# A change to a kernel

A Trainium2 kernel in Tile for eight cores. Each change is traced through the code before it is run; then its result is given, and at the end why.

## The inputs

From the reference program:

~~~python
D_MODEL = 2048
BATCH = 1
SEQ = 256
DEPTH = 2
N_A = DEPTH // 2
N_B = DEPTH - N_A
POOL_WINDOWS = (2, 4, 8, 16)
N_POOL_GROUPS = len(POOL_WINDOWS)
POOL_GROUP = D_MODEL // N_POOL_GROUPS
N_DIFF_HEADS = D_MODEL // 256
DIFF_HEAD_DIM = D_MODEL // N_DIFF_HEADS // 2
V_HEAD_DIM = 2 * DIFF_HEAD_DIM
ROT_DIM = DIFF_HEAD_DIM // 4
ROPE_THETA = 500000.0
Q_BLOCK = 128
D_FF = -(-8 * D_MODEL // (3 * 256)) * 256
EPS = 1e-6
kernel_name = "yoco_pool_diffattn_hybrid"
_drawn_inputs = setup_float32
def setup_float32(seed: int = 0) -> dict:
    key = jax.random.key(0)
    ks = jax.random.split(key, 20)
    f32 = jnp.float32
    D = D_MODEL
    def gain(k, shape):
        return 1.0 + 0.05 * jax.random.normal(k, shape, f32)
    return {
        "x": jax.random.normal(ks[0], (BATCH, SEQ, D), f32),
        "norm_mix_pre": gain(ks[1], (DEPTH, D)),
        "norm_mix_post": gain(ks[2], (DEPTH, D)),
        "norm_ffn_pre": gain(ks[3], (DEPTH, D)),
        "norm_ffn_post": gain(ks[4], (DEPTH, D)),
        "w_pool": jax.random.normal(ks[5], (N_A, N_POOL_GROUPS, POOL_GROUP, POOL_GROUP), f32) * POOL_GROUP ** -0.5,
        "pool_scale": 1.0 + 0.1 * jax.random.normal(ks[6], (N_A, D), f32),
        "kv_norm": gain(ks[7], (D,)),
        "w_kv": jax.random.normal(ks[8], (D, 2 * D), f32) * D ** -0.5,
        "w_q": jax.random.normal(ks[9], (N_B, D, D), f32) * D ** -0.5,
        "lambda_q1": 0.1 * jax.random.normal(ks[10], (N_B, DIFF_HEAD_DIM), f32),
        "lambda_k1": 0.1 * jax.random.normal(ks[11], (N_B, DIFF_HEAD_DIM), f32),
        "lambda_q2": 0.1 * jax.random.normal(ks[12], (N_B, DIFF_HEAD_DIM), f32),
        "lambda_k2": 0.1 * jax.random.normal(ks[13], (N_B, DIFF_HEAD_DIM), f32),
        "subln_gain": gain(ks[14], (N_B, V_HEAD_DIM)),
        "w_o": jax.random.normal(ks[15], (N_B, D, D), f32) * D ** -0.5,
        "w_ffn_gate": jax.random.normal(ks[16], (DEPTH, D, D_FF), f32) * D ** -0.5,
        "w_ffn_up": jax.random.normal(ks[17], (DEPTH, D, D_FF), f32) * D ** -0.5,
        "w_ffn_down": jax.random.normal(ks[18], (DEPTH, D_FF, D), f32) * D_FF ** -0.5,
    }
def setup_float32(seed=0):
    import zlib
    import numpy as np
    out = dict(_drawn_inputs(seed))
    spreads = {}
    factors = {}
    for name, (base, spread) in spreads.items():
        noise = np.random.default_rng([zlib.crc32(name.encode()), seed]).standard_normal(out[name].shape)
        drawn = base * np.exp(spread * noise) if base else spread * noise
        out[name] = __import__('jax').numpy.asarray(drawn.astype(out[name].dtype))
    for name, factor in factors.items():
        out[name] = (out[name] * factor).astype(out[name].dtype)
    return out
def setup_inputs():
    return {k: jnp.asarray(v).astype(jnp.bfloat16) for k, v in setup_float32(0).items()}
~~~

## The kernel

This version passes the check below. Parts that the changes do not touch are left out, as marked.

~~~python
import math
from contextlib import ExitStack
import ml_dtypes
import numpy as np
import concourse.bass as bass
from concourse import mybir
from concourse.replica_groups import CoreAddress, get_dma_mask_from_physical, logical_to_physical_core_id
BF = mybir.dt.bfloat16
F32 = mybir.dt.float32
I32 = mybir.dt.int32
AF = mybir.ActivationFunctionType
ALU = mybir.AluOpType
AX = mybir.AxisListType
D = 2048
# ... lines 15 to 20 left out
LAMBDA_INIT = 0.8 - 0.6 * math.exp(-0.3)
# ... lines 22 to 76 left out
def routes(arm):
    key = (arm.node_id_4 % 2, arm.logical % 128)
    if key not in _ROUTES:
# ... lines 80 to 93 left out
class Order:
    def __init__(self):
        self.now = 0.0
        self.events = {}
        self.tasks = []
        self.free = {"g": [0, 1, 2, 3, 4, 5], "y": [0], "st": [0]}
    def add(self, prio, gen):
        self.tasks.append({"prio": prio, "at": 0.0, "event": None, "bank": None, "gen": gen, "give": None})
    def drive(self, gen):
        give = None
        while True:
            try:
                step = gen.send(give)
            except StopIteration:
                return
            give = self.free[step[1]].pop(0) if step[0] == "acq" else None
            if step[0] == "rel":
# ... lines 111 to 116 stand in the diff
                return False
            t["at"], t["event"] = max(t["at"], self.events[t["event"]]), None
        return t["bank"] is None or bool(self.free[t["bank"]])
    def run(self):
        while self.tasks:
            ready = [t for t in self.tasks if self.ready(t)]
            assert ready, [(t["event"], t["bank"]) for t in self.tasks]
# ... lines 124 to 127 left out
            t = min(due, key=lambda t: t["prio"])
            if t["bank"] is not None:
                t["give"], t["bank"] = self.free[t["bank"]].pop(0), None
            give, t["give"] = t["give"], None
            try:
                step = t["gen"].send(give)
# ... lines 134 to 149 left out
def kernel(tc, ins, outs):
    nc = tc.nc
    pid = nc.sync.partition_id()
    bfc_d = nc.inline_tensor(_bf_consts().astype(ml_dtypes.bfloat16), name="bfc")
    f32c_d = nc.inline_tensor(_f32_consts(), name="f32c")
    ptab_d = nc.inline_tensor(_pool_tables().astype(ml_dtypes.bfloat16), name="ptab")
    with ExitStack() as st:
        const = st.enter_context(tc.sbuf_pool(name="const", bufs=1))
        wpool = st.enter_context(tc.sbuf_pool(name="wts", bufs=1))
        work = st.enter_context(tc.sbuf_pool(name="work", bufs=1))
        psum = st.enter_context(tc.psum_pool(name="psum", bufs=1))
        hb = [const.tile([128, 8, 256], BF, name=f"hb{h}") for h in range(2)]
        rin = [const.tile([128, 2048], BF, name=f"rin{h}") for h in range(2)]
        cc = st.enter_context(
            tc.collective(
                replica_groups=GROUPS,
                shared_outs=[b[:] for b in (*hb, *rin)],
                sems=NSEM,
            )
        )
        sems = iter(cc.sems)
        st.enter_context(tc.manual_schedule())
# ... lines 172 to 178 stand in the diff
class Kernel:
    def __init__(self, tc, ins, outs, pid, const, wpool, work, psum, hb, rin, cc, sems, bfc_d, f32c_d, ptab_d):
        self.__dict__.update(locals())
        self.nc = tc.nc
        self.last_pe = None
        self.inc = 16
    def mm(self, out, lhsT, rhs, start, stop, **kw):
        self.last_pe = self.nc.tensor.matmul(out, lhsT=lhsT, rhs=rhs, start=start, stop=stop, **kw)
    def bank(self, cls):
        i = yield ("acq", cls)
        tag = f"{cls}{i}"
        return self.psum.tile([128, 512], F32, name=tag, tag=tag, bufs=1), ("rel", cls, i)
    def wt(self, shape, dt, name, tag=None, bufs=1):
        return self.work.tile(shape, dt, name=name, tag=tag or name, bufs=bufs)
    def rsqrt(self, out, ms, tmp, scale=1.0):
        p = ms.shape[0]
        self.nc.scalar.activation(tmp, ms, AF.Ln, bias=self.eps[0:p, :], scale=scale)
        self.nc.scalar.activation(out, tmp, AF.Exp, scale=-0.5)
    def load(self, out, in_, after=None):
        d = self.nc.sync.dma_start(out=out, in_=in_)
        if after is not None:
            self.tc.add_manual_dep(
                d.ins, after.ins.name,
# ... lines 202 to 208 stand in the diff
                if only0 and d:
                    dst = bass.Dst(None, rid=rid, pnc=pnc, write_sem=sem.sem)
                    tell.append(bass.RemoteDMATransfer(dma_engine_mask=mask, srcs=[], dsts=[dst]))
# ... lines 212 to 229 stand in the diff
    def arrive(self, key):
        sem, ap = self.pending.pop(key)
# ... lines 232 to 238 stand in the diff
        sA = nc.s_assert_within(
            nc.sync.snap((pid > 0) * (pid * 16 - 16)), 0, 96,
            skip_runtime_bounds_check_because="pid is in 0..7, so the start is 0 or 16 * (pid - 1)",
        )
        self.load(self.xo[0:32, :], ins["x"][0, bass.ds(sA, 32), :])
        self.load(self.xo[32:64, :], ins["x"][0, bass.ds(pid * 16 + 112, 32), :])
        self.load(self.ptab[:], self.ptab_d[bass.ds(pid * 64, 64), :])
        g1t = const.tile([128, 128], BF, name="g1t")
        bfc = const.tile([128, 1552], BF, name="bfc_s")
# ... lines 248 to 259 stand in the diff
        self.ident, self.sel16, self.rot = bfc[:, 0:128], bfc[:, 128:144], bfc[:, 144:272]
        self.mask = bfc[:, 272:400]
        self.cosT, self.sinT = f32c[:, 0:256], f32c[:, 256:512]
        self.wp = []
        for g in range(4):
            t = self.sm()
            self.load(t[:].rearrange("p (k n) -> p k n", k=4), ins["w_pool"][0, g, :, :].rearrange("(k p) n -> p k n", p=128))
            self.wp.append(t[:].rearrange("p (k n) -> p k n", k=4))
        self.gu = {0: [None] * 8, 1: [None] * 8}
        self.wd = {}
        self.wdz = const.tile([128, 2, 2048], BF, name="wdz")
        self.load_gu(0, 0)
        self.load_gu(0, 1)
        self.eps = const.tile([128, 1], F32, name="eps")
        self.ones = const.tile([128, 128], F32, name="ones")
        self.blk = const.tile([128, 128], F32, name="blk")
        self.acts = [const.tile([128, 6, 128], BF, name=f"act{h}") for h in range(2)]
        nc.vector.memset(self.eps[:], EPS)
        nc.vector.memset(self.ones[:], 1.0 / D)
        for a in self.acts:
            nc.gpsimd.memset(a[0:64, 0, :], 0.0)
# ... lines 281 to 289 stand in the diff
    def setup_late(self):
        nc, const, ins = self.nc, self.const, self.ins
        nc.gpsimd.dma_start(out=self.bfc[:, 144:1552], in_=self.bfc_d[:, 144:1552])
        nc.gpsimd.dma_start(out=self.f32c[:], in_=self.f32c_d[:, :])
        for j in range(8):
# ... lines 295 to 327 stand in the diff
            self.load(self.wdz[64:128, l, :], self.ins["w_ffn_down"][l, 0:64, :], after)
        self.wd[l, c] = t
    def loads(self):
        ins, pid = self.ins, self.pid
        q = ins["w_q"][0, :, :].rearrange("(k p) n -> p k n", p=128)
        k = ins["w_kv"][:, bass.ds(pid * 256, 256)].rearrange("(k p) n -> p k n", p=128)
        v = ins["w_kv"][:, bass.ds(pid * 256 + 2048, 256)].rearrange("(k p) n -> p k n", p=128)
        self.wqkv = {}
        for half in range(2):
            for n, src, g in (("q", q, self.gain("mix_pre", 1)), ("k", k, self.gain("kv")), ("v", v, self.gain("kv"))):
                t = self.sm()
                t3 = t[:].rearrange("p (k n) -> p k n", k=8)
                self.load(t3, src[:, 8 * half : 8 * half + 8, :], self.last_pe)
                self.wqkv[n, half] = (t3, g[:, 8 * half : 8 * half + 8])
                yield ("lat", 1800)
# ... lines 343 to 350 left out
        for kp in range(8):
            self.load_gu(1, kp, self.last_pe)
            yield ("set", "gu1_%d" % kp, 5000)
            yield ("lat", 3000)
        for c in range(4):
            self.load_wd(1, c, self.last_pe)
            yield ("set", "wd1_%d" % c, 5000)
            yield ("lat", 3000)
    def scale_weights(self):
        for half in range(2):
            for n in "qkv":
                yield ("wait", "w%s%d" % (n, half))
                t3, g = self.wqkv[n, half]
                for k in range(8):
                    self.nc.vector.tensor_scalar(t3[:, k, :], t3[:, k, :], g[:, k : k + 1], None, ALU.mult)
                    if k % 2:
                        yield ("lat", 300)
                yield ("set", "s%s%d" % (n, half), 100)
# ... lines 369 to 376 stand in the diff
            op0=ALU.mult, op1=ALU.add, accum_out=ssq[:, 1:2],
        )
        nc.vector.tensor_tensor(ssq[:, 2:3], ssq[:, 0:1], ssq[:, 1:2], ALU.add)
        r0 = const.tile([64, 2], F32, name="r0")
        self.rsqrt(r0[:, 0:1], ssq[:, 2:3], r0[:, 1:2], scale=1.0 / D)
# ... lines 382 to 387 stand in the diff
                k = 8 * b + kk
                self.mm(ps[:, 64 * kk : 64 * kk + 64], xo[:, 128 * k : 128 * k + 128], pv[:, k // 4, :], True, True)
            pr = ps[:].rearrange("p (k c) -> p k c", k=8)
            nc.vector.tensor_tensor(
                mixT[:, 8 * b : 8 * b + 8, :], pr[:, :, 0:32],
                self.gain("mix_pre", 0)[:, 8 * b : 8 * b + 8].unsqueeze(2).to_broadcast([128, 8, 32]), ALU.mult,
            )
            for h in range(2):
# ... lines 396 to 402 stand in the diff
            for f in range(4 * g, 4 * g + 4):
                for c4 in range(4):
                    self.mm(
                        ps[:, 32 * f : 32 * f + 32], self.wp[g][:, c4, 128 * (f % 4) : 128 * (f % 4) + 128],
                        mixT[:, 4 * g + c4, :], c4 == 0, c4 == 3,
                    )
            nc.vector.tensor_tensor(
# ... lines 410 to 423 stand in the diff
        nc.scalar.copy(self.sxx[h][:], p[:, 0:16])
        yield rel
        if g_pre is not None:
            nc.vector.tensor_tensor(v3(self.xgp[h][:]), x3, g_pre.unsqueeze(2).to_broadcast([128, 16, 16]), ALU.mult)
# ... lines 428 to 438 stand in the diff
        for c in range(4):
            ks = slice(4 * c, 4 * c + 4)
            if pool:
                yield ("wait", "yp%d" % c)
                yc = self.yp[:, ks, 16 * h : 16 * h + 16]
            else:
                yield ("wait", key + str(c))
                if y is None:
                    y, yrel = yield from self.bank("y")
                self.arrive(key + str(c))
                for k in range(4 * c, 4 * c + 4):
                    self.mm(y[:, 16 * k : 16 * k + 16], self.rin[h][:, 128 * k : 128 * k + 128], self.sel16, True, True)
# ... lines 451 to 457 stand in the diff
                return g[:, ks].unsqueeze(2).to_broadcast([128, 4, 16])
            nc.vector.tensor_tensor(yg3[:, ks, :], yc, bc(g_post), ALU.mult)
            nc.scalar.activation(S4[:, 0, ks, :], yc, AF.Square)
            nc.vector.tensor_tensor(S4[:, 2, ks, :], x3[:, ks, :], yg3[:, ks, :], ALU.mult)
            nc.scalar.activation(S4[:, 1, ks, :], yg3[:, ks, :], AF.Square)
            nc.vector.tensor_reduce(
                rd[:, c, :].rearrange("p (s t) -> p s t", s=3), S4[:, :, ks, :].rearrange("p s k t -> p s t k"), AX.X, ALU.add
            )
            if g_pre is not None:
                nc.vector.tensor_tensor(ygp3[:, ks, :], yg3[:, ks, :], bc(g_pre), ALU.mult)
        if y is not None:
            yield yrel
# ... lines 470 to 479 stand in the diff
        nc.vector.tensor_tensor(a[:], a[:], r1[:], ALU.mult)
        nc.vector.tensor_tensor(a[:], a[:], self.sxx[h][:], ALU.add)
        self.rsqrt(r2[:], a[:], tmp[:])
# ... lines 483 to 499 stand in the diff
            nc.vector.tensor_tensor(self.xT[h][:], self.xT[h][:], yg[:], ALU.add)
        else:
            nc.vector.tensor_copy(self.xT[h][:], t[:])
        yield ("set", "x_" + out_key, 400)
        if next_pre != "final":
            yield ("lat", 600)
            yield from self.prep(h, next_pre)
# ... lines 507 to 511 left out
    def hview(self, h, k):
        return self.hb[h][:, :, 16 * k : 16 * k + 16]
    def gu_evac(self, h, bi, p, s):
        nc, a = self.nc, self.acts[h]
        p3 = p[:].rearrange("p (b t) -> p b t", t=128)
        lo, hi = slice(0, 64), slice(64, 128)
        if bi == 2:
            nc.vector.tensor_tensor(a[:, 3:6, :], s[:, 3:6, :], p3[:, 0:3, :], ALU.mult)
# ... lines 520 to 528 stand in the diff
            nc.vector.tensor_tensor(s[hi, 5, :], p3[lo, 0, :], e[lo, 0, :], ALU.mult)
            nc.vector.tensor_tensor(a[hi, 0, :], s[hi, 0, :], p3[hi, 0, :], ALU.mult)
        else:
            nc.vector.tensor_tensor(s[lo, 4:6, :], p3[hi, 0:2, :], e[hi, 0:2, :], ALU.mult)
            nc.vector.tensor_tensor(s[hi, 3:5, :], p3[lo, 0:2, :], e[lo, 0:2, :], ALU.mult)
            nc.vector.tensor_tensor(a[:, 1:3, :], s[:, 1:3, :], p3[:, 2:4, :], ALU.mult)
    def gu_mm(self, l, h, p, bi, k, start, stop):
        t = self.gu[l][k // 2]
        for j, o in enumerate(self.BANKS[bi]):
            self.mm(
                p[:, 128 * j : 128 * j + 128], t[:, k % 2, o : o + 128], self.hview(h, k), start and j == 0, stop,
# ... lines 540 to 546 stand in the diff
        for grp in groups:
            for k0, k1 in phases:
                if grp[0] == 0:
                    for i, (a, b) in enumerate(AG_PIECES):
                        if i == arrived and a < k1:
                            yield ("wait", in_key + str(i))
                            self.arrive(in_key + str(i))
                            arrived += 1
                for kp in range(k0 // 2, k1 // 2):
                    yield ("wait", "gu%d_%d" % (l, kp))
                for bi in grp:
                    if banks[bi] is None:
                        banks[bi], rels[bi] = yield from self.bank("g")
                    n = len(self.BANKS[bi])
                    for j, o in enumerate(self.BANKS[bi]):
                        for k in range(k0, k1):
                            t = self.gu[l][k // 2]
                            self.mm(
# ... lines 565 to 567 left out
                        yield ("pe", (k1 - k0) * MM)
# ... lines 569 to 571 left out
        yield ("lat", 900)
        for c in range(4):
            yield ("wait", "wd%d_%d" % (l, c))
            p, rel = yield from self.bank("g")
            for kc in range(6):
                w = self.wd[l, c][:, kc - 1, :] if kc else self.wdz[:, l, 512 * c : 512 * c + 512]
# ... lines 578 to 584 stand in the diff
                nc_op = self.nc.scalar.copy(d[:], p[:])
            yield rel
            self.send_a2a(h, d, c, out_key + str(c))
            yield ("set", out_key + str(c), 3800)
    def attention(self, h, in_key, out_key):
        nc = self.nc
        nk = h + 1
        yield ("wait", in_key + "0")
        p, prel = yield from self.bank("g")
        pvv, vrel = yield from self.bank("g")
        for i, (k0, k1) in enumerate(AG_PIECES):
            yield ("wait", in_key + str(i))
            self.arrive(in_key + str(i))
            for n, dst, o in (("q", p, 0), ("k", p, 256), ("v", pvv, 0)):
                if i in (0, 2):
                    yield ("wait", "s%s%d" % (n, k0 // 8))
                w = self.wqkv[n, k0 // 8][0]
                for j in range(2):
                    for k in range(k0, k1):
                        self.mm(
                            dst[:, o + 128 * j : o + 128 * j + 128], w[:, k % 8, 128 * j : 128 * j + 128], self.hview(h, k),
# ... lines 606 to 614 stand in the diff
        self.mm(pr[:], self.rot, qs[:], True, True)
# ... lines 616 to 628 stand in the diff
        nc.scalar.copy(self.vt[h][:], pvv[:, 256:512])
        yield prel
        yield vrel
        yield rrel
        yield ("lat", 2100)
        ps, rel = yield from self.bank("g")
        s3 = ps[:].rearrange("p (j k) -> p j k", j=2)[:, :, 0 : 128 * nk]
        for j in range(2):
# ... lines 637 to 658 stand in the diff
        yield ("lat", 2300 + 500 * nk)
        pt, rel = yield from self.bank("g")
# ... lines 661 to 667 stand in the diff
        po, rel = yield from self.bank("g")
        for c in range(2):
            for b in range(nk):
                self.mm(
                    po[:, 128 * c : 128 * c + 128], self.vt[b][:, 128 * c : 128 * c + 128], aT[:, 128 * b : 128 * b + 128],
# ... lines 673 to 682 stand in the diff
        pq, rel = yield from self.bank("g")
# ... lines 684 to 690 stand in the diff
        for c in range(4):
            pd, rel = yield from self.bank("g")
# ... lines 693 to 699 stand in the diff
                nc.scalar.activation(d[:], pd[:], AF.Copy, scale=ro[:, 0:1])
            yield rel
            self.send_a2a(h, d, c, out_key + str(c))
            yield ("set", out_key + str(c), 3800)
# ... lines 704 to 710 stand in the diff
        for u in range(2):
            nc.vector.tensor_copy(xz[:, u, :].rearrange("p (j c) -> p j c", c=144)[:, :, 0:16], x4[:, u, :, :])
        yield ("lat", 2500)
        p, rel = yield from self.bank("y")
        for u in range(2):
            for j in range(8):
                self.mm(
                    p[:, 128 * u : 128 * u + 128], xz[:, u, 128 * j : 128 * j + 128], self.ident, j == 0, j == 7,
                )
            yield ("pe", 8 * MM)
        nc.scalar.copy(self.xtk[h][:], p[:, 0:256])
        yield rel
    def final(self, h, key):
        nc = self.nc
        yield ("wait", key + "0")
        p, rel = yield from self.bank("y")
        shift = self.bfc[:, 528:1552].rearrange("p (j m) -> p j m", j=8)
        for c in range(4):
            yield ("wait", key + str(c))
            self.arrive(key + str(c))
# ... lines 731 to 740 stand in the diff
        pm, rel = yield from self.bank("st")
        self.mm(pm[:, 0:1], self.blk[:], fs[:], True, True)
        yield ("pe", 200)
        r = self.wt([128, 2], F32, "fr")
        self.rsqrt(r[:, 0:1], pm[:, 0:1], r[:, 1:2])
        yield rel
# ... lines 747 to 753 stand in the diff
            eng = nc.sync if j % 2 else nc.scalar
            eng.dma_start(out=dst, in_=self.hb[h][16 * j : 16 * j + 16, :, :])
    def build(self):
        self.xtk = {}
        self.kT = self.const.tile([128, 2, 256], BF, name="kT")
        self.vt = [self.const.tile([128, 256], BF, name=f"vt{h}") for h in range(2)]
        self.setup()
# ... lines 761 to 774 stand in the diff
        for c in range(4):
# ... lines 776 to 784 stand in the diff
        order.add(8, self.scale_weights())
        order.add(4, self.ffn(0, 0, "agA0_", "raA0_", [(2 * i, 2 * i + 2) for i in range(8)]))
        order.add(5, self.ffn(0, 1, "agB0_", "raB0_", AG_PIECES, bank_split=True))
        order.add(0, self.chain(0, "raA0_", ffn0, None, "agA1_", g("ffn_pre", 1)))
        order.add(1, self.chain(1, "raB0_", ffn0, None, "agB1_", g("ffn_pre", 1)))
        order.add(2, self.attention(0, "agA1_", "raA1_"))
        order.add(3, self.attention(1, "agB1_", "raB1_"))
        order.add(0, self.chain(0, "raA1_", g("mix_post", 1), g("ffn_pre", 1), "agA2_", "final"))
        order.add(1, self.chain(1, "raB1_", g("mix_post", 1), g("ffn_pre", 1), "agB2_", "final"))
        order.add(6, self.ffn(1, 0, "agA2_", "raA2_", AG_PIECES))
        order.add(7, self.ffn(1, 1, "agB2_", "raB2_", AG_PIECES))
        order.add(6, self.x_tok(0, "agA2_"))
        order.add(7, self.x_tok(1, "agB2_"))
# ... lines 798 to 800 stand in the diff
~~~

## The check

Each version is built for the chip and then run in the instruction-level simulator with its race detector on. The run must end, and the outputs must be finite and agree with the reference within bounds. A version can fail by a data race, a semaphore race, a deadlock, NaN or inf, wrong values, a read of memory that it has not written, or a refusal by the build. The simulator fills memory that was never written with NaN and refuses most reads of bytes that still belong to an earlier tile. Tile gives a tile its slot at its first write; tiles of one tag take their slots in the order in which the code first writes them, while other ready work may be reordered; a deadlock over slots is found when the kernel is built.

## Change 1, to the kernel above

~~~diff
--- before.py
+++ after.py
@@ -111,6 +111,8 @@
                 self.free[step[1]].append(step[2])
             elif step[0] == "set":
                 self.events[step[1]] = step[2]
+            elif step[0] == "wait":
+                return
     def ready(self, t):
         if t["event"] is not None:
             if t["event"] not in self.events:
@@ -172,7 +174,7 @@
         Kernel(tc, ins, outs, pid, const, wpool, work, psum, hb, rin, cc, sems, bfc_d, f32c_d, ptab_d).build()
 MM = 66
 AG_PIECES = ((0, 4), (4, 8), (8, 16))
-NSEM = 6 * len(AG_PIECES) + 6 * 4 + 2
+NSEM = 6 * len(AG_PIECES) + 6 * 4 + 2 + 14
 SCALE = 128.0 ** -0.5
 def v3(ap):
     return ap.rearrange("p (k t) -> p k t", t=16)
@@ -202,7 +204,7 @@
                 mybir.DependencyInfo(mybir.DependencyClass.Sync, mybir.DependencyReason.DATA), reason="paced load",
             )
         return d
-    def exchange(self, sem, src_of, dst_of, only0=False):
+    def exchange(self, sem, local, src_of, dst_of, only0=False):
         for arm in self.tc.SwitchCoreId([mybir.EngineType.Pool], n=512):
             data, tell = [], []
             for d, pnc, rid, mask in routes(arm):
@@ -212,18 +214,35 @@
                 else:
                     dst = bass.Dst(dst_of(arm.logical % 8), rid=rid, pnc=pnc, write_sem=sem.sem)
                     data.append(bass.RemoteDMATransfer(dma_engine_mask=mask, srcs=[src_of(d)], dsts=[dst]))
-            self.cc.remote_dma_fused(data)
+            self.cc.remote_dma_fused(data, local_sem=local)
             if tell:
-                self.cc.remote_dma_fused(tell)
+                self.cc.remote_dma_fused(tell, local_sem=local)
+    def settle(self, keep):
+        for entry in [e for e in self.sent[: len(self.sent) - keep] if e[1] == e[3]]:
+            self.sent.remove(entry)
+            local, n, srcs, _ = entry
+            self.cc.wait_inc(local, n, acquire_for_writing=srcs, block_collective=True)
     def send_ag(self, h, hs, k0, k1, key):
+        if k0 == 0:
+            self.settle(1)
+            self.sent.append([next(self.sems), 0, [hs[:]], 16 * len(AG_PIECES)])
+            self.ag_entry = self.sent[-1]
+        self.ag_entry[1] += 16
         sem = next(self.sems)
         a, b = 16 * k0, 16 * k1
-        self.exchange(sem, lambda d: hs[:, a:b], lambda r: self.hb[h][:, r, a:b])
+        self.exchange(sem, self.ag_entry[0], lambda d: hs[:, a:b], lambda r: self.hb[h][:, r, a:b])
         self.pending[key] = (sem, self.hb[h][:, :, a:b])
     def send_a2a(self, h, src, c, key):
+        if key[:-1] not in self.a2a:
+            self.settle(1)
+            self.a2a[key[:-1]] = [next(self.sems), 0, [], 64]
+            self.sent.append(self.a2a[key[:-1]])
+        entry = self.a2a[key[:-1]]
+        entry[1] += 16
+        entry[2].append(src[:])
         sem = next(self.sems)
         self.exchange(
-            sem, lambda d: src[16 * d : 16 * d + 16, :],
+            sem, entry[0], lambda d: src[16 * d : 16 * d + 16, :],
             lambda r: self.rin[h][16 * r : 16 * r + 16, 512 * c : 512 * c + 512],
         )
         self.pending[key] = (sem, self.rin[h][:, 512 * c : 512 * c + 512])
@@ -232,7 +251,7 @@
         self.cc.wait_inc(sem, 16, acquire=[ap])
     def setup(self):
         nc, const, wpool, ins, pid = self.nc, self.const, self.wpool, self.ins, self.pid
-        self.pending = {}
+        self.pending, self.sent, self.a2a = {}, [], {}
         self.xo = const.tile([64, D], BF, name="xo")
         self.ptab = const.tile([64, 256], BF, name="ptab_s")
         nc.scalar.preload_act_table_set("natural_log_exp_and_others")
@@ -248,12 +267,9 @@
         nc.scalar.dma_start(out=bfc[:, 0:144], in_=self.bfc_d[:, 0:144])
         for i, n in enumerate(["norm_mix_pre", "norm_mix_post", "norm_ffn_pre", "norm_ffn_post"]):
             nc.scalar.dma_start(out=g1t[32 * i : 32 * i + 32, :], in_=ins[n][:, :].rearrange("l (k p) -> (l k) p", p=128))
-        g2t = const.tile([38, 128], BF, name="g2t")
+        g2t = const.tile([32, 128], BF, name="g2t")
         nc.gpsimd.dma_start(out=g2t[16:32, :], in_=ins["pool_scale"][0, :].rearrange("(k p) -> k p", p=128))
         nc.gpsimd.dma_start(out=g2t[0:16, :], in_=ins["kv_norm"][:].rearrange("(k p) -> k p", p=128))
-        nc.gpsimd.dma_start(out=g2t[32:34, :], in_=ins["subln_gain"][0, :].rearrange("(k p) -> k p", p=128))
-        for i, n in enumerate(["lambda_q1", "lambda_k1", "lambda_q2", "lambda_k2"]):
-            nc.gpsimd.dma_start(out=g2t[34 + i : 35 + i, :], in_=ins[n][:, :])
         f32c = const.tile([128, 512], F32, name="f32c_s")
         gtok = const.tile([128, 256], BF, name="gtok")
         self.gtok, self.f32c, self.bfc = gtok, f32c, bfc
@@ -281,9 +297,9 @@
         nc.gpsimd.memset(self.wdz[0:64, :, :], 0.0)
         ps = self.psum.tile([128, 512], F32, name="g5", tag="g5", bufs=1)
         self.mm(ps[:, 0:128], g1t[:], self.ident, True, True)
-        self.mm(ps[:, 128:166], g2t[:], bfc[0:38, 0:38], True, True)
-        self.G = const.tile([128, 166], F32, name="G")
-        nc.vector.tensor_copy(self.G[:], ps[:, 0:166])
+        self.mm(ps[:, 128:160], g2t[:], bfc[0:32, 0:32], True, True)
+        self.G = const.tile([128, 160], F32, name="G")
+        nc.vector.tensor_copy(self.G[:], ps[:, 0:160])
         self.xT = [const.tile([128, 256], F32, name=f"xT{h}") for h in range(2)]
         self.sxx = [const.tile([128, 16], F32, name=f"sxx{h}") for h in range(2)]
         self.xgp = [const.tile([128, 256], F32, name=f"xgp{h}") for h in range(2)]
@@ -295,33 +311,42 @@
             src = ins["norm_ffn_post"][1, 256 * j : 256 * j + 256].partition_broadcast(16)
             nc.gpsimd.dma_start(out=self.gtok[16 * j : 16 * j + 16, :], in_=src)
     def lambdas(self):
-        nc, const, G = self.nc, self.const, self.G
+        nc, const, ins = self.nc, self.const, self.ins
+        g3t = const.tile([6, 128], BF, name="g3t")
+        nc.gpsimd.dma_start(out=g3t[0:2, :], in_=ins["subln_gain"][0, :].rearrange("(k p) -> k p", p=128))
+        for i, n in enumerate(["lambda_q1", "lambda_k1", "lambda_q2", "lambda_k2"]):
+            nc.gpsimd.dma_start(out=g3t[2 + i : 3 + i, :], in_=ins[n][:, :])
+        yield ("lat", 0)
+        ps, rel = yield from self.bank("g")
+        self.mm(ps[:, 0:6], g3t[:], self.bfc[0:6, 0:6], True, True)
+        G = const.tile([128, 6], F32, name="G3")
+        nc.vector.tensor_copy(G[:], ps[:, 0:6])
         lp = const.tile([128, 2], F32, name="lp")
-        lv = G[:, 162:166].rearrange("p (a b) -> p a b", b=2)
+        lv = G[:, 2:6].rearrange("p (a b) -> p a b", b=2)
         nc.vector.tensor_tensor(lp[:].unsqueeze(2), lv[:, :, 0:1], lv[:, :, 1:2], ALU.mult)
-        ps = self.psum.tile([128, 512], F32, name="g4", tag="g4", bufs=1)
-        self.mm(ps[:, 0:2], self.ones[:], lp[:], True, True)
+        self.mm(ps[:, 8:10], self.ones[:], lp[:], True, True)
         le = const.tile([128, 2], F32, name="le")
-        nc.scalar.activation(le[:], ps[:, 0:2], AF.Exp, scale=float(D))
+        nc.scalar.activation(le[:], ps[:, 8:10], AF.Exp, scale=float(D))
+        yield rel
         self.nlam = const.tile([128, 1], F32, name="nlam")
         nc.vector.tensor_tensor(self.nlam[:], le[:, 1:2], le[:, 0:1], ALU.subtract)
         nc.vector.tensor_scalar(self.nlam[:], self.nlam[:], -LAMBDA_INIT, None, ALU.add)
         self.subg = const.tile([128, 2], F32, name="subg")
-        nc.vector.tensor_scalar(self.subg[:], G[:, 160:162], 1.0 - LAMBDA_INIT, None, ALU.mult)
+        nc.vector.tensor_scalar(self.subg[:], G[:, 0:2], 1.0 - LAMBDA_INIT, None, ALU.mult)
         nc.vector.tensor_copy(self.blk[:], self.bfc[:, 400:528])
     def gain(self, vec, l=0):
         i = {"mix_pre": 0, "mix_post": 32, "ffn_pre": 64, "ffn_post": 96, "kv": 128, "pool": 144}[vec] + 16 * l
         return self.G[:, i : i + 16]
     def sm(self):
-        return self.wpool.tile([128, 2048], BF, name="sm", tag="sm", bufs=9)
+        return self.wpool.tile([128, 2048], BF, name="sm", tag="sm", bufs=8)
     def load_gu(self, l, kp, after=None):
-        t = self.wpool.tile([128, 2, 1408], BF, name="gu", tag="gu", bufs=10)
+        t = self.wpool.tile([128, 2, 1408], BF, name="gu", tag="gu", bufs=8)
         for i, n in enumerate(("w_ffn_gate", "w_ffn_up")):
             src = self.ins[n][l, 256 * kp : 256 * kp + 256, :].rearrange("(k p) n -> p k n", p=128)
             self.load(t[:, :, FF * i : FF * i + FF], src, after)
         self.gu[l][kp] = t
     def load_wd(self, l, c, after=None):
-        t = self.wpool.tile([128, 5, 512], BF, name="wd", tag="wd", bufs=5)
+        t = self.wpool.tile([128, 5, 512], BF, name="wd", tag="wd", bufs=4)
         w = self.ins["w_ffn_down"][l, 64:704, 512 * c : 512 * c + 512]
         self.load(t[:], w.rearrange("(k p) n -> p k n", p=128), after)
         if c == 0:
@@ -369,8 +394,8 @@
     def pool(self):
         nc, const, xo = self.nc, self.const, self.xo
         ssq = const.tile([64, 3], F32, name="ssq")
-        junk = self.wt([64, 1024], BF, "junk", tag="t1")
-        junk2 = self.wt([64, 1024], BF, "junk2", tag="t2")
+        junk = self.wt([64, 1024], BF, "junk", tag="t10")
+        junk2 = self.wt([64, 1024], BF, "junk2", tag="t20")
         nc.scalar.activation(junk[:], xo[:, 0:1024], AF.Square, accum_out=ssq[:, 0:1])
         nc.vector.tensor_tensor_reduce(
             out=junk2[:], in0=xo[:, 1024:2048], in1=xo[:, 1024:2048], scale=1.0, scalar=0.0,
@@ -382,6 +407,7 @@
         pv = self.ptab[:].rearrange("p (w c) -> p w c", w=4)
         nc.vector.tensor_scalar(pv[:, :, 0:32], pv[:, :, 0:32], r0[:, 0:1], None, ALU.mult)
         mixT = const.tile([128, 16, 32], BF, name="mixT")
+        sums = []
         for b in range(2):
             ps, rel = yield from self.bank("g")
             for kk in range(8):
@@ -396,7 +422,13 @@
                 nc.scalar.copy(v3(self.xT[h][:])[:, 8 * b : 8 * b + 8, :], pr[:, :, 32 + 16 * h : 48 + 16 * h])
             yield rel
         for h in range(2):
-            yield from self.prep(h, self.gain("ffn_pre", 0))
+            x3 = v3(self.xT[h][:])
+            nc.vector.tensor_tensor(v3(self.xgp[h][:]), x3, self.gain("ffn_pre", 0).unsqueeze(2).to_broadcast([128, 16, 16]), ALU.mult)
+            sq = self.wt([128, 16, 16], F32, "psq", bufs=2)
+            nc.scalar.activation(sq[:], x3, AF.Square)
+            rd = self.wt([128, 16], F32, "prd", bufs=2)
+            nc.vector.tensor_reduce(rd[:], sq[:].rearrange("p k t -> p t k"), AX.X, ALU.add)
+            sums.append(rd)
         self.yp = const.tile([128, 16, 32], F32, name="yp")
         ps, rel = yield from self.bank("g")
         for g in range(4):
@@ -410,14 +442,21 @@
                 self.yp[:, 4 * g : 4 * g + 4, :], ps[:, 128 * g : 128 * g + 128].rearrange("p (k t) -> p k t", t=32),
                 self.gain("pool")[:, 4 * g : 4 * g + 4].unsqueeze(2).to_broadcast([128, 4, 32]), ALU.mult,
             )
+            if g == 0:
+                p, prel = yield from self.bank("y")
+                for h in range(2):
+                    self.mm(p[:, 16 * h : 16 * h + 16], self.ones[:], sums[h][:], True, True)
+                    nc.scalar.copy(self.sxx[h][:], p[:, 16 * h : 16 * h + 16])
+                yield prel
             yield ("set", "yp%d" % g, 0)
+            yield ("wait", "stop")
         yield rel
     def prep(self, h, g_pre):
         nc = self.nc
         x3 = v3(self.xT[h][:])
-        sq = self.wt([128, 16, 16], F32, "psq")
+        sq = self.wt([128, 16, 16], F32, "psq", bufs=2)
         nc.scalar.activation(sq[:], x3, AF.Square)
-        rd = self.wt([128, 16], F32, "prd")
+        rd = self.wt([128, 16], F32, "prd", bufs=2)
         nc.vector.tensor_reduce(rd[:], sq[:].rearrange("p k t -> p t k"), AX.X, ALU.add)
         p, rel = yield from self.bank("y")
         self.mm(p[:, 0:16], self.ones[:], rd[:], True, True)
@@ -428,11 +467,11 @@
     def chain(self, h, key, g_post, g_pre, out_key, next_pre, pool=False):
         nc = self.nc
         x3 = v3(self.xT[h][:])
-        S4 = self.wt([128, 3, 16, 16], F32, "S4")
-        yg = self.wt([128, 256], F32, "yg", bufs=2)
-        ygp = self.wt([128, 256], F32, "ygp") if g_pre is not None else yg
+        S4 = self.wt([128, 3, 16, 16], F32, "S4%d" % h)
+        yg = self.wt([128, 256], F32, "yg%d" % h)
+        ygp = self.wt([128, 256], F32, "ygp%d" % h) if g_pre is not None else yg
         yg3, ygp3 = v3(yg[:]), v3(ygp[:])
-        rd = self.wt([128, 4, 48], F32, "rd")
+        rd = self.wt([128, 4, 48], F32, "rd%d" % h)
         y = sb = None
         def stat(c, sb):
             self.mm(sb[:, 0:48], self.ones[:], rd[:, c, :], c == 0, c == 3)
@@ -451,7 +490,7 @@
                 yc = v3(y[:, 0:256])[:, ks, :]
             if c:
                 if sb is None:
-                    sb, srel = yield from self.bank("st")
+                    sb, srel = yield from self.bank("g" if pool else "st")
                 stat(c - 1, sb)
             yield ("pe", 140)
             def bc(g):
@@ -470,10 +509,10 @@
         yield ("lat", 1100)
         stat(3, sb)
         yield ("pe", 130)
-        r1 = self.wt([128, 16], F32, "r1")
-        r2 = self.wt([128, 16], F32, "r2")
-        tmp = self.wt([128, 16], F32, "rtmp")
-        a = self.wt([128, 16], F32, "ra")
+        r1 = self.wt([128, 16], F32, "r1%d" % h)
+        r2 = self.wt([128, 16], F32, "r2%d" % h)
+        tmp = self.wt([128, 16], F32, "rtmp%d" % h)
+        a = self.wt([128, 16], F32, "ra%d" % h)
         self.rsqrt(r1[:], sb[:, 0:16], tmp[:])
         nc.vector.tensor_tensor(a[:], sb[:, 16:32], r1[:], ALU.mult)
         nc.vector.scalar_tensor_tensor(a[:], sb[:, 32:48], 2.0, a[:], ALU.mult, ALU.add)
@@ -483,17 +522,18 @@
         yield srel
         def bt(r, n=16):
             return r[:].unsqueeze(1).to_broadcast([128, n, 16])
-        t = self.wt([128, 256], F32, "xn")
+        t = self.wt([128, 256], F32, "xn%d" % h)
         src = self.xgp[h] if g_pre is not None else self.xT[h]
         nc.vector.tensor_tensor(v3(t[:]), ygp3, bt(r1), ALU.mult)
         nc.vector.tensor_tensor(t[:], t[:], src[:], ALU.add)
-        hs = self.wt([128, 256], BF, "hs", bufs=2)
+        hs = self.wt([128, 256], BF, "hs", bufs=4)
         for i, (k0, k1) in enumerate(AG_PIECES):
             d = nc.vector.tensor_tensor(v3(hs[:])[:, k0:k1, :], v3(t[:])[:, k0:k1, :], bt(r2, k1 - k0), ALU.mult)
-            if i == 0:
-                self.last_hs = d
+            self.last_hs = d
             self.send_ag(h, hs, k0, k1, out_key + str(i))
             yield ("set", out_key + str(i), (4600, 5800, 8200)[i])
+        if pool:
+            yield ("wait", "stop")
         yield ("lat", 1800)
         if g_pre is not None:
             nc.vector.tensor_tensor(yg3, yg3, bt(r1), ALU.mult)
@@ -520,9 +560,10 @@
             return
         n = 4 if bi == 0 else 2
         e = self.wt([128, 4, 128], F32, "sig")
-        nc.scalar.activation(e[:, 0:n, :], p3[:, 0:n, :], AF.Exp, scale=-1.0)
-        nc.vector.tensor_scalar(e[:, 0:n, :], e[:, 0:n, :], 1.0, None, ALU.add)
-        nc.vector.reciprocal(e[:, 0:n, :], e[:, 0:n, :])
+        e = e[:, 0:n, :]
+        nc.scalar.activation(e, p3[:, 0:n, :], AF.Exp, scale=-1.0)
+        nc.scalar.activation(e, e, AF.Ln, bias=1.0)
+        nc.scalar.activation(e, e, AF.Exp, scale=-1.0)
         if bi == 0:
             nc.vector.tensor_tensor(s[lo, 1:4, :], p3[hi, 1:4, :], e[hi, 1:4, :], ALU.mult)
             nc.vector.tensor_tensor(s[hi, 0:3, :], p3[lo, 1:4, :], e[lo, 1:4, :], ALU.mult)
@@ -540,7 +581,7 @@
                 skip_group_check=True,
             )
     def ffn(self, l, h, in_key, out_key, phases, bank_split=False):
-        s = self.wt([128, 6, 128], F32, "silu")
+        s = self.wt([128, 6, 128], F32, "silu%d" % h)
         banks, rels = [None] * 3, [None] * 3
         arrived = 0
         groups = [(0,), (1, 2)] if bank_split else [(0, 1, 2)]
@@ -578,7 +619,7 @@
                 self.mm(p[:], self.acts[h][:, kc, :], w, kc == 0, kc == 5)
                 if kc % 2:
                     yield ("pe", 8 * MM)
-            d = self.wt([128, 512], BF, "dnp", bufs=5)
+            d = self.wt([128, 512], BF, "dnp", bufs=12)
             if c % 2:
                 nc_op = self.nc.vector.tensor_copy(d[:], p[:])
             else:
@@ -606,9 +647,9 @@
                             k == 0 and j == 0 and n != "k", k == 15, skip_group_check=True,
                         )
                     yield ("pe", (k1 - k0) * MM)
-        qs = self.wt([128, 512], BF, "qs")
+        qs = self.wt([128, 512], BF, "qs%d" % h)
         nc.scalar.copy(qs[:], p[:])
-        vT = self.wt([128, 256], BF, "vT")
+        vT = self.wt([128, 256], BF, "vT%d" % h)
         nc.vector.tensor_copy(vT[:], pvv[:, 0:256])
         yield ("lat", 800)
         pr, rrel = yield from self.bank("g")
@@ -616,13 +657,13 @@
         for j in range(2):
             self.mm(pvv[:, 256 + 128 * j : 384 + 128 * j], vT[:, 128 * j : 128 * j + 128], self.ident, True, True)
         yield ("pe", 8 * MM)
-        t1 = self.wt([128, 4, 128], F32, "t1")
-        t2 = self.wt([128, 4, 128], F32, "t2")
+        t1 = self.wt([128, 4, 128], F32, "t1%d" % h)
+        t2 = self.wt([128, 4, 128], F32, "t2%d" % h)
         cb = self.cosT[:, 128 * h : 128 * h + 128].unsqueeze(1).to_broadcast([128, 4, 128])
         sb = self.sinT[:, 128 * h : 128 * h + 128].unsqueeze(1).to_broadcast([128, 4, 128])
         nc.vector.tensor_tensor(t1[:], p[:].rearrange("p (b t) -> p b t", t=128), cb, ALU.mult)
         nc.vector.tensor_tensor(t2[:], pr[:].rearrange("p (b t) -> p b t", t=128), sb, ALU.mult)
-        qT = self.wt([128, 2, 128], BF, "qT")
+        qT = self.wt([128, 2, 128], BF, "qT%d" % h)
         kT = self.kT
         nc.vector.tensor_tensor(kT[:, :, 128 * h : 128 * h + 128], t1[:, 2:4, :], t2[:, 2:4, :], ALU.add)
         nc.vector.tensor_tensor(qT[:], t1[:, 0:2, :], t2[:, 0:2, :], ALU.add)
@@ -637,22 +678,22 @@
             self.mm(s3[:, j, :], qT[:, j, :], kT[:, j, 0 : 128 * nk], True, False, skip_group_check=True)
             self.mm(s3[:, j, 128 * h : 128 * h + 128], self.ident, self.mask, False, True, skip_group_check=True)
         yield ("pe", (2 + 2 * nk) * MM)
-        mx = self.wt([128, 2], F32, "mx")
-        nmx = self.wt([128, 2], F32, "nmx")
+        mx = self.wt([128, 2], F32, "mx%d" % h)
+        nmx = self.wt([128, 2], F32, "nmx%d" % h)
         nc.vector.tensor_reduce(mx[:], s3, AX.X, ALU.max)
         nc.vector.tensor_scalar(nmx[:], mx[:], -SCALE, None, ALU.mult)
-        pe = self.wt([128, 2, 256], F32, "pe", tag="t1")
-        sm = self.wt([128, 2], F32, "smx")
+        pe = self.wt([128, 2, 256], F32, "pe", tag="t1%d" % h)
+        sm = self.wt([128, 2], F32, "smx%d" % h)
         for j in range(2):
             nc.scalar.activation(
                 pe[:, j, 0 : 128 * nk], s3[:, j, :], AF.Exp, bias=nmx[:, j : j + 1], scale=SCALE, accum_out=sm[:, j : j + 1]
             )
         yield rel
-        ri = self.wt([128, 2], F32, "ri")
+        ri = self.wt([128, 2], F32, "ri%d" % h)
         nc.vector.reciprocal(ri[:], sm[:])
         nc.vector.tensor_tensor(ri[:, 1:2], ri[:, 1:2], self.nlam[:], ALU.mult)
         nc.vector.tensor_scalar(pe[:, 0, 0 : 128 * nk], pe[:, 0, 0 : 128 * nk], ri[:, 0:1], None, ALU.mult)
-        am = self.wt([128, 256], BF, "am")
+        am = self.wt([128, 256], BF, "am%d" % h)
         nc.vector.scalar_tensor_tensor(
             am[:, 0 : 128 * nk], pe[:, 1, 0 : 128 * nk], ri[:, 1:2], pe[:, 0, 0 : 128 * nk], ALU.mult, ALU.add
         )
@@ -661,7 +702,7 @@
         for b in range(nk):
             self.mm(pt[:, 128 * b : 128 * b + 128], am[:, 128 * b : 128 * b + 128], self.ident, True, True)
         yield ("pe", nk * MM)
-        aT = self.wt([128, 256], BF, "aT")
+        aT = self.wt([128, 256], BF, "aT%d" % h)
         nc.scalar.copy(aT[:, 0 : 128 * nk], pt[:, 0 : 128 * nk])
         yield rel
         yield ("lat", 650)
@@ -673,10 +714,10 @@
                     b == 0, b == nk - 1,
                 )
         yield ("pe", 2 * nk * MM)
-        oT = self.wt([128, 2, 128], BF, "oT")
+        oT = self.wt([128, 2, 128], BF, "oT%d" % h)
         for c in range(2):
             nc.vector.tensor_scalar(oT[:, c, :], po[:, 128 * c : 128 * c + 128], self.subg[:, c : c + 1], None, ALU.mult)
-        osq = self.wt([128, 256], F32, "osq", tag="t2")
+        osq = self.wt([128, 256], F32, "osq", tag="t2%d" % h)
         nc.scalar.activation(osq[:], po[:, 0:256], AF.Square)
         yield rel
         yield ("lat", 600)
@@ -684,7 +725,7 @@
         for c in range(2):
             self.mm(pq[:, 0:1], osq[:, 128 * c : 128 * c + 128], self.ones[:, 0:1], c == 0, c == 1)
         yield ("pe", 300)
-        ro = self.wt([128, 2], F32, "ro")
+        ro = self.wt([128, 2], F32, "ro%d" % h)
         self.rsqrt(ro[:, 0:1], pq[:, 0:1], ro[:, 1:2], scale=float(D) / 256.0)
         yield rel
         yield ("wait", "wo")
@@ -693,7 +734,7 @@
             for kc in range(2):
                 self.mm(pd[:], oT[:, kc, :], self.wo[kc][:, 512 * c : 512 * c + 512], kc == 0, kc == 1)
             yield ("pe", 8 * MM)
-            d = self.wt([128, 512], BF, "dnp", bufs=5)
+            d = self.wt([128, 512], BF, "dnp", bufs=12)
             if c % 2:
                 nc.vector.tensor_scalar(d[:], pd[:], ro[:, 0:1], None, ALU.mult)
             else:
@@ -704,7 +745,7 @@
     def x_tok(self, h, key):
         nc = self.nc
         yield ("wait", "x_" + key)
-        xz = self.const.tile([128, 2, 1152], BF, name=f"xz{h}")
+        xz = self.wt([128, 2, 1152], BF, "xz")
         nc.gpsimd.memset(xz[:], 0.0)
         self.xtk[h] = self.const.tile([128, 256], F32, name=f"xtk{h}")
         x4 = self.xT[h][:].rearrange("p (j u t) -> p u j t", u=2, t=16)
@@ -731,10 +772,10 @@
             for j in (2 * c, 2 * c + 1):
                 self.mm(p[:, 0:256], shift[:, j, :], self.rin[h][:, 256 * j : 256 * j + 256], j == 0, j == 7)
             yield ("pe", 4 * MM)
-        sq = self.wt([128, 256], F32, "fsq", tag="t2")
+        sq = self.wt([128, 256], F32, "fsq", tag="t2%d" % h)
         fs = self.wt([128, 1], F32, "fs")
         nc.scalar.activation(sq[:], p[:, 0:256], AF.Square, accum_out=fs[:])
-        pg = self.wt([128, 256], F32, "pg", tag="t1")
+        pg = self.wt([128, 256], F32, "pg", tag="t1%d" % h)
         nc.vector.tensor_tensor(pg[:], p[:, 0:256], self.gtok[:], ALU.mult)
         yield ("lat", 700)
         yield rel
@@ -747,7 +788,9 @@
         ob = self.wt([128, 256], BF, "ob", bufs=2)
         nc.vector.scalar_tensor_tensor(ob[:], pg[:], r[:, 0:1], self.xtk[h][:], ALU.mult, ALU.add)
         sem = next(self.sems)
-        self.exchange(sem, lambda d: ob[:], lambda r: self.hb[h][:, r, :], only0=True)
+        local = next(self.sems)
+        self.exchange(sem, local, lambda d: ob[:], lambda r: self.hb[h][:, r, :], only0=True)
+        self.sent.append([local, 16, [ob[:]], 16])
         self.cc.wait_inc(sem, 16, acquire=[self.hb[h][:]])
         for j in range(8):
             dst = self.outs[0][0, 128 * h : 128 * h + 128, 256 * j : 256 * j + 256].rearrange("(R t) c -> t R c", t=16)
@@ -761,14 +804,25 @@
         g = self.gain
         order = Order()
         ffn0 = g("ffn_post", 0)
-        order.drive(self.pool())
-        for h, name in ((0, "agA0_"), (1, "agB0_")):
-            order.drive(self.chain(h, None, g("mix_post", 0), g("ffn_pre", 0), name, None, pool=True))
-            self.load_gu(0, 2 + h, self.last_hs)
+        pool = self.pool()
+        chains = [
+            self.chain(h, None, g("mix_post", 0), g("ffn_pre", 0), n, None, pool=True) for h, n in ((0, "agA0_"), (1, "agB0_"))
+        ]
+        for c in chains:
+            order.drive(c)
+        for gi in range(4):
+            order.drive(pool)
+            for h in range(2):
+                order.drive(chains[h])
+                if gi == 3:
+                    self.load_gu(0, 2 + h, self.last_hs)
+        order.drive(pool)
+        for c in chains:
+            order.drive(c)
         for i in range(3):
-            order.events["agB0_%d" % i] += 1500
+            order.events["agB0_%d" % i] += 2500
         for kp in range(4, 8):
-            self.load_gu(0, kp)
+            self.load_gu(0, kp, self.last_hs)
         for kp in range(8):
             order.events["gu0_%d" % kp] = max(0, kp - 1) * 2300
         order.events["agA0_0"] = 0
@@ -776,9 +830,9 @@
             self.load_wd(0, c)
             order.events["wd0_%d" % c] = 16000 + 2300 * c
         self.setup_late()
-        self.lambdas()
+        order.add(2, self.lambdas())
         def loads():
-            yield ("lat", 14000)
+            yield ("lat", 24000)
             gen = self.loads()
             yield from gen
         order.add(9, loads())
@@ -798,3 +852,4 @@
         order.add(0, self.final(0, "raA2_"))
         order.add(1, self.final(1, "raB2_"))
         order.run()
+        self.settle(0)
~~~

### Trace

1. Hunks in order.
   - `drive` returns on a `wait`. `NSEM` grows by 14. `exchange` takes `local` and passes it as `local_sem`; `settle` is new. `send_ag` and `send_a2a` record entries in `sent`.
   - `g2t` shrinks to 32 rows and `G` to 160 columns; `lambdas` becomes a task with its own `g3t`, a "g" bank and `G3`.
   - `sm` goes 9 to 8, `gu` 10 to 8, `wd` 5 to 4.
   - `pool` stops after each group; its statistics move to g == 0. The pool chains take "g" instead of "st".
   - Many work tags split per `h`; `hs` 4, `dnp` 12, `psq` and `prd` 2 buffers; `xz` becomes one shared work tag.
   - The sigmoid becomes Exp, Ln, Exp. `build` interleaves pool and chains and paces loads; a last `settle(0)` is added.

2. Semaphore count. Arrivals use 6 × 3 + 6 × 4 + 2 = 44. Locals use 6 for the gathers, 6 for the a2a groups and 2 in `final`, which is 14. The total of 58 equals the new `NSEM`.

3. Does the local count match? A gather makes three exchanges, entry 16, 32, 48, equal to `16 * len(AG_PIECES)`. An a2a group reaches 64 after four. `settle` takes only entries with `e[1] == e[3]`, so no partial total is waited for, and each local has one wait.

4. `final` issues both `data` and `tell` on one local, yet records 16. Is the total 16 or 32? The receiver waits 16 for eight senders, so a transfer posts 2 on its destination semaphore. Counted the same way locally, a full exchange posts 8 × 2 = 16, and the split one posts 2 from `data` plus 14 from `tell`, again 16. If each fused call posted 16 whatever its transfers, the total would be 32 and `tell` could satisfy the wait. The Trainium skill does not say what a fused call posts on `local_sem`. The printed masks per destination favour 16, so this is a residual risk.

5. Can `ag_entry` be overwritten midway? In `build`, `drive(chains[0])` at gi = 3 sends all three pieces before `drive(chains[1])` starts. In `run`, `set` lies between pieces; the chains have priorities 0 and 1 and `min(due, ...)` picks. Chain 0 cannot lose to chain 1, and chain 1 can be cut only if chain 0 becomes due between its pieces. The handling of `set` is in lines left out; nothing printed advances time there.

6. Slots of `hs`, written before its `settle`. First trip: `sent` is empty, and nothing settles. At agB0, `sent[:0]` is empty. At raA0_0, `sent` is [agA0, agB0] and agA0 is waited for. raB0_0 or an earlier send settles agB0. The fifth `hs` (agA2) reuses agA0's slot and the sixth agB0's; both waits stand earlier on the Pool stream. No cycle over these slots.

7. Slots of `dnp`: 24 tiles over 12. Tile 13 needs tile 1, of raA0. If raB0 began before agA1, the `settle(1)` at agA1 covers raA0; otherwise raB0's start finds [raA0, agA1] and covers it. Tiles 17 to 24 need raB0 and raA1. raA1 is settled at whichever of raB1's start or agA2 comes second, since then it is no longer newest. raB0 is complete before agB1 can be sent, and later sends settle it. A local wait depends only on this core's own sends, so Pool does not wait for a peer there.

8. Interleaving of `pool`. First drive: banks g0 and g1 are taken and released, `ps` is g2, then at g == 0 "y" is taken, `sxx[0]` and `sxx[1]` are written, and "y" is released. `yp0` is written and pool returns at `("wait", "stop")`. Each chain, parked at `yp0`, runs c = 0 and parks at `yp1`. At c = 1 the chains take g3 and g4 while pool holds g2, so three of six banks are out. At gi = 3 the chains finish statistics, read `sxx` and `xgp` already written, send, and park at "stop". The last drives release `ps` and complete the chains; `prep` finds "y" free.

9. Bits in PSUM. Each `ps` group closes before the next start, and DVE reads only closed columns. The page "PSUM — Partial Sum Buffer" says `first_mm` clears bits, not data, so earlier columns survive. `stat` runs alone in its bank, start at c == 0. The two `sums` matmuls are single. Same-bank engine pairs are ordered by Tile.

10. `lambdas`. `g3t` rows 0:2 and 2:6 are both loaded, and the matmul reads `g3t[:]` against `bfc[0:6, 0:6]`, inside the early `bfc[:, 0:144]` load. Output [128, 6]; `G[:, 2:6]` holds lambdas, `G[:, 0:2]` the gain. The pair product lands at `ps[:, 8:10]` after the copy out. `blk` reads `bfc[:, 400:528]`, loaded by `setup_late`, called first. `nlam` and `subg` exist before attention uses them, because the task is due at time 0 at priority 2. `gain` stops at column 160.

11. Sigmoid. Exp of -x, Ln(1·e + 1), Exp of the negative equals 1/(1+exp(-x)). All are in the preloaded set. `e` narrows to n; later slices reach 1:4 with n = 4 and 0:2 with n = 2. The immediate `bias=1.0` is legal: the ScalarE page allows immediates.

12. Weights. `gu` takes eight layer-0 tiles in eight slots; layer 1 waits for releases by matmuls that need no later load. `sm` has 4 + 6 tiles plus the `wo` tiles of hidden lines; the seventh and later reuse `wp` slots. `wd` reuses after layer 0. Sync loads that layer 0 needs precede all of these. `load_gu(0, kp, self.last_hs)` waits on DVE work that needs only earlier loads.

13. Space, in bytes per partition. Const: 51,820. Weights: 32,768 + 45,056 + 20,480 = 98,304. Work: `dnp` 12,288, t tags 8,192, `S4` 6,144, `silu` 6,144, `xz` 4,608, the rest 22,748, together 60,124. Sum 210,248 against about 212,800 (about 208 KiB, the SBUF page's usable size), leaving about 2,600. Padding small tiles to 32 bytes costs a few hundred. Against the earlier version growth is about 1.4 KB. It fits if `wo` is in `sm`.

14. `xz` with one slot. The second memset on Pool waits for the first `x_tok`'s matmuls. Could it be emitted first and block Pool sends? `x_tok(1)` has priority 7, so it is picked only when `x_tok(0)` is not due, for example in its 2500 latency or lacking "y". It also needs `x_agB2_`, set after chain 1 released "y" and a further 1100 + 1800. Normally the first matmuls are out by then; a small schedule risk stays.

15. Reuse of remote destinations. A peer overwrites `hb[h]` only after receiving results computed from it, and `rin[h]` only after the gather that followed its reads. The new local waits loosen nothing; they order source reuse.

16. Weighing. No certain fault was found. The riskiest new access is reuse of `hs` and `dnp` by later writes, closed by `self.cc.wait_inc(local, n, acquire_for_writing=srcs, block_collective=True)` emitted early enough. The leftovers are the split count in `final` (a semaphore race), the shared `xz` and the thin space margin. The version is expected to pass.

Verdict before the run: it passes the check (chance of passing: 66 in 100).

### Result

The version passed the check.

## Why change 1 passed

A near version deadlocked:

~~~text
concourse.bass_interp.DeadlockException: Deadlock detected!
Tile dnp_14394 (needed by I-14395, InstTensorScalarPtr from kernel.py::739) is waiting for a slot of tag 'dnp' (without tag= or offset=, a tile's tag is its name) of pool 'work' (bufs=5); all of that tag's slots are held by dnp_11741, dnp_12260, dnp_12778, dnp_13296, dnp_13850.
If the tiles on a line above must be live at the same time, raise bufs= for their tag or give some of them another tag.
Core 0, ins I-14396, BassTileSwitchBlock from kernel.py::208 deadlocked waiting for instruction I-14395, InstTensorScalarPtr from kernel.py::739 to complete in instruction I-14396
[cut]
~~~

From that version to this one:

~~~diff
--- before.py
+++ after.py
@@ -527,5 +527,5 @@
         nc.vector.tensor_tensor(v3(t[:]), ygp3, bt(r1), ALU.mult)
         nc.vector.tensor_tensor(t[:], t[:], src[:], ALU.add)
-        hs = self.wt([128, 256], BF, "hs", bufs=2)
+        hs = self.wt([128, 256], BF, "hs", bufs=4)
         for i, (k0, k1) in enumerate(AG_PIECES):
             d = nc.vector.tensor_tensor(v3(hs[:])[:, k0:k1, :], v3(t[:])[:, k0:k1, :], bt(r2, k1 - k0), ALU.mult)
@@ -620,5 +620,5 @@
                 if kc % 2:
                     yield ("pe", 8 * MM)
-            d = self.wt([128, 512], BF, "dnp", bufs=5)
+            d = self.wt([128, 512], BF, "dnp", bufs=12)
             if c % 2:
                 nc_op = self.nc.vector.tensor_copy(d[:], p[:])
@@ -735,5 +735,5 @@
                 self.mm(pd[:], oT[:, kc, :], self.wo[kc][:, 512 * c : 512 * c + 512], kc == 0, kc == 1)
             yield ("pe", 8 * MM)
-            d = self.wt([128, 512], BF, "dnp", bufs=5)
+            d = self.wt([128, 512], BF, "dnp", bufs=12)
             if c % 2:
                 nc.vector.tensor_scalar(d[:], pd[:], ro[:, 0:1], None, ALU.mult)
~~~

The easiest break is the `dnp` slot count. A tile `d` is written before `send_a2a` calls `self.settle(1)`, and `settle` leaves the newest entry of `sent` without a declared wait. The slot of `d` stays held until `wait_inc(local, ..., block_collective=True)`, which names `d`, has run as a wait on Pool, and that wait holds this collective's later sends.

The near version shows the case at `bufs=5`. Four slots are held by dnp_11741 to dnp_13296, 518 or 519 ids apart, likely one complete four-chunk exchange that `settle(1)` kept. dnp_13850 is likely the attention's chunk 0. Chunk 1 (I-14395, the `tensor_scalar`) wants a sixth slot. The wait that would free one comes only with a later exchange, behind this one's sends, so the Switch block I-14396 waits for I-14395 for ever. Which exchange holds the four is not named. The diff also raises `hs` from 2 to 4; the message names only `dnp`, so nothing shown says that this line was needed.

`bufs=12` covers three whole exchanges: tile 13 reuses tile 1, whose wait is emitted by then. Both `dnp` lines must agree, since ffn and attention share the tag. The rule, that a slot frees only after its send's declared wait, comes from the code, the message and the settled meaning of `block_collective=True`.

On a chip. No chip run of this version is shown, and a pass in the simulator leaves that open.

The trace in hindsight. The forecast was right, and step 7 decided it: 24 tiles over 12 slots, with each reused group settled earlier.

Step 12 is false in "the seventh and later reuse `wp` slots": `bufs=8` with four `wp` tiles first leaves four fresh slots, so the ninth tile is the first to reuse.

Step 13 recounts exactly: 51,820 + 98,304 + 60,124 = 210,248, leaving about 2,600; its growth is 1,384 bytes.

Step 4's count for `final` was a guess, and step 5 rested on left-out lines; step 14's `xz` order was also a guess. The pass settles all three for this check, together with the space margin of step 13.

To carry over. When remote sends gain local completion waits that are emitted only at a later exchange, count the source tag's slots as the kept exchange, the current one and any that interleaves, remembering that each tile is written before its own `settle`.
